# Two-layer transformer with pooling, compressed and windowed sparse attention, and cross-attention

A Trainium2 kernel in Tile, and a series of changes to it. Each change is traced through the code, then its result is given.

The kernel keeps the residual stream as eight [128, 512] tiles `self.x[k]` and passes it through two layers of feed-forward, mixing (pooling in layer 0, `nsa` in layer 1), cross-attention and feed-forward. `Stream` loads fp32 weights into `wraw` tiles, and ScalarE and VectorE (with GpSimd for odd tiles during `nsa`) split them into a high and a low F32R half, so that `mm3` reaches near-fp32 products with three matmuls. In `nsa` the 64 units (group, head, query block) run as a software pipeline: `begin` computes a unit's softmax, and `before` and `after` do its transposes and value products `LAG` trips later, with the next group's projections as filler. Attention tiles share slots by tag: `b2` has 35 during `nsa`, `b8` has 3, and PSUM has eight banks under tag `ps`. Tile derives the semaphores from the tiles' reads and writes, and `take` asserts that weights are asked for in the order in which they were packed.

## The inputs

The reference program's inputs, by name, type and shape:

~~~text
x: float32 [1, 512, 1024]
mem: float32 [1, 256, 1024]
ffn1_norm: float32 [2, 1024]
ffn1_w_in: float32 [2, 1024, 5632]
ffn1_w_out: float32 [2, 2816, 1024]
mix_norm: float32 [2, 1024]
xattn_norm: float32 [2, 1024]
mem_norm: float32 [2, 1024]
xattn_w_q: float32 [2, 1024, 1024]
xattn_w_kv: float32 [2, 1024, 2048]
xattn_w_o: float32 [2, 1024, 1024]
ffn2_norm: float32 [2, 1024]
ffn2_w_in: float32 [2, 1024, 5632]
ffn2_w_out: float32 [2, 2816, 1024]
pool_w: float32 [1, 4, 256, 256]
pool_b: float32 [1, 1024]
pool_scale: float32 [1, 1024]
nsa_w_in: float32 [1, 1024, 2608]
nsa_cmp_pos: float32 [1, 2, 32, 64]
nsa_cmp_w1: float32 [1, 2, 2048, 256]
nsa_cmp_w2: float32 [1, 2, 256, 64]
nsa_w_o: float32 [1, 1024, 1024]
gla_w_in: float32 [0, 1024, 3088]
gla_w_gate_up: float32 [0, 16, 512]
gla_b_gate: float32 [0, 512]
gla_norm: float32 [0, 256]
gla_w_o: float32 [0, 1024, 1024]
conv_w_in: float32 [0, 1024, 2048]
conv_b_in: float32 [0, 2048]
conv_dw: float32 [0, 31, 1024]
conv_b_dw: float32 [0, 1024]
conv_ln_g: float32 [0, 1024]
conv_ln_b: float32 [0, 1024]
conv_w_out: float32 [0, 1024, 1024]
conv_b_out: float32 [0, 1024]
final_norm: float32 [1024]
~~~

## The kernel

This version passes the check below. Parts that the changes do not touch are left out, as marked.

~~~python
import numpy as np
import concourse.bass as bass
import concourse.tile as tile
from concourse import mybir
from concourse.masks import make_identity, make_causal_mask
F32 = mybir.dt.float32
F32R = mybir.dt.float32r
BF16 = mybir.dt.bfloat16
AF = mybir.ActivationFunctionType
ALU = mybir.AluOpType
AX = mybir.AxisListType
P = 128
D = 1024
S = 512
NMEM = 256
DK = D // P
DFF = 2816
FK = DFF // P
NT = S // P
DEPTH = 2
EPS = 1e-6
NEG = -1e30
POOL_WINDOWS = (2, 4, 8, 16)
XH = 4
XDH = D // XH
NG = 4
NR = 4
DH = 64
KVW = NG * DH
NCMP = 31
CB = 32
HID = 256
COL_KC = D
COL_VC = D + KVW
COL_KS = D + 2 * KVW
COL_VS = D + 3 * KVW
COL_KW = D + 4 * KVW
COL_VW = D + 5 * KVW
COL_GT = D + 6 * KVW
WT = 512
LAG = 3
FILL = ([0, 0, 3, 6, 9, 14, 16, 17, 18, 20, 22, 24, 24, 24, 24, 24],
        [2, 4, 6, 8, 10, 12, 14, 16, 18, 21, 24, 26, 28, 32, 36, 40],
        [2, 4, 6, 8, 10, 12, 14, 16, 18, 21, 24, 26, 28, 32, 36, 40])
VECS = ["ffn1_norm/0", "ffn1_norm/1", "mix_norm/0", "mix_norm/1", "xattn_norm/0", "xattn_norm/1",
        "mem_norm/0", "mem_norm/1", "ffn2_norm/0", "ffn2_norm/1", "pool_b/0", "pool_scale/0", "final_norm"]
def segs_first(outs, k0, k1):
    for k in range(k0, k1):
        for name, c0 in outs:
            yield (name, k * P, c0, P)
def segs_dense(outs, k0=0, k1=DK):
    for name, c0 in outs:
        for k in range(k0, k1):
            yield (name, k * P, c0, P)
def cols(name, c0, n):
    return [(name, c0 + m * P) for m in range(n)]
def ffn_outs(f, l):
    return [(f"{f}_w_in/{l}", gu * DFF + i * P) for i in range(FK) for gu in range(2)]
def segs_ffn(f, l):
    outs = ffn_outs(f, l)
    yield from segs_first(outs[:4], 0, DK)
    yield from segs_dense(outs[4:])
    yield from segs_dense(cols(f"{f}_w_out/{l}", 0, DK), 0, FK)
def segs_memk(l, hd):
    yield from segs_dense(cols(f"xattn_w_kv/{l}", hd * XDH, 2))
def segs_memv(l):
    for half in range(2):
        for k in range(DK):
            yield (f"xattn_w_kv/{l}", k * P, D + half * 512, 512)
def segs_xattn(l):
    q, o = cols(f"xattn_w_q/{l}", 0, DK), cols(f"xattn_w_o/{l}", 0, DK)
    yield from segs_first(q[:4], 0, DK)
    yield from segs_dense(q[4:])
    yield from segs_first(o[:4], 0, DK)
    yield from segs_dense(o[4:])
def segs_pool():
    for g in range(4):
        for m in range(2):
            for k in range(2):
                yield ("pool_w", g * 256 + k * P, m * P, P)
W_NSA = "nsa_w_in/0"
def segs_nsa_v(br):
    for k in range(DK):
        yield (W_NSA, k * P, COL_VW if br else COL_VS, KVW + 48 * br)
def segs_nsa_w1(kv):
    for c in range(16):
        yield ("nsa_cmp_w1", kv * 2048 + c * P, 0, HID)
def segs_nsa_w2(kv):
    for c in range(2):
        yield ("nsa_cmp_w2", kv * 256 + c * P, 0, P)
def segs_nsa_k(g):
    yield from segs_dense([("nsa_w_k", g * P)])
def segs_nsa_q(g, c):
    yield from segs_dense(cols(W_NSA, g * 256 + c * P, 1))
def segs_nsa_fill(g):
    if g < NG - 1:
        yield from segs_nsa_k(g + 1)
        yield from segs_nsa_q(g + 1, 0)
        yield from segs_nsa_q(g + 1, 1)
    else:
        yield from segs_memk(1, 0)
    if g > 0:
        yield from segs_dense(cols("nsa_w_o/0", 0, DK), 2 * g - 2, 2 * g)
    if g == NG - 1:
        yield from segs_memk(1, 1)
NSA_START = "AAK" * 8 + "QQQQtQQQQWBBBB0BBRBBRBBR1BBRBBRBBRRRV"
def segs_nsa():
    yield from segs_nsa_v(0)
    yield from segs_dense(cols(W_NSA, COL_KC, 2))
    yield from segs_dense(cols(W_NSA, COL_VC, 2))
    yield from segs_nsa_v(1)
    parts = {"A": segs_nsa_w1(0), "K": segs_nsa_k(0), "Q": segs_nsa_q(0, 0), "W": segs_nsa_w2(0),
             "B": segs_nsa_w1(1), "R": segs_nsa_q(0, 1), "V": segs_nsa_w2(1)}
    for c in NSA_START:
        if c in "WV":
            yield from parts[c]
        elif c in parts:
            yield next(parts[c])
    for g in range(NG):
        yield from segs_nsa_fill(g)
    yield from segs_memk(1, 2)
    yield from segs_memk(1, 3)
    yield from segs_memv(1)
    yield from segs_dense(cols("nsa_w_o/0", 0, DK), 6, 8)
def all_segs():
    for l in range(DEPTH):
        yield from segs_ffn("ffn1", l)
        if l == 0:
# ... lines 129 to 131 left out
            yield from segs_pool()
        else:
            yield from segs_nsa()
        yield from segs_xattn(l)
        yield from segs_ffn("ffn2", l)
def plan():
# ... lines 138 to 145 left out
    tiles.append((cur, off, n))
    return tiles, off + P * n
TILES, WTOTAL = plan()
class Stream:
    RAW, HL, AHEAD = 4, 5, 3
    def __init__(self, nc, dram, raw_pool, hl_pool):
        self.nc, self.dram, self.raw_pool, self.hl_pool = nc, dram, raw_pool, hl_pool
        self.where = [(t, j) for t, (segs, _, _) in enumerate(TILES) for j in range(len(segs))]
        self.pos = 0
        self.raw, self.hl = [], []
        self.use_pool = False
    def load(self, n):
        while len(self.raw) < min(n, len(TILES)):
            _, off, w = TILES[len(self.raw)]
            r = self.raw_pool.tile([P, WT], F32, name="wraw")
            self.nc.sync.dma_start(r[:, :w], bass.AP(tensor=self.dram.tensor, offset=self.dram.offset + off,
                                                     ap=[[w, P], [1, w]]))
            self.raw.append(r)
    def split(self, n):
        while len(self.hl) < min(n, len(TILES)):
            self.load(len(self.hl) + self.RAW)
            t = len(self.hl)
            w = TILES[t][2]
            self.hl.append(self.hl_pool.tile([P, 2, WT], F32R, name="whl"))
            self.nc.scalar.copy(self.hl[t][:, 0, :w], self.raw[t][:, :w])
            if t > 0:
                self.low(t - 1)
            if t == len(TILES) - 1:
                self.low(t)
    def low(self, t):
        w, hl = TILES[t][2], self.hl[t]
        eng = self.nc.gpsimd if self.use_pool and t % 2 else self.nc.vector
        eng.tensor_sub(hl[:, 1, :w], self.raw[t][:, :w], hl[:, 0, :w].bitcast(F32))
    def take(self, *seg):
        t, j = self.where[self.pos]
        segs = TILES[t][0]
        assert segs[j] == seg, (segs[j], seg)
        if j == 0:
            self.split(t + self.AHEAD + 1)
        self.pos += 1
        c = sum(s[3] for s in segs[:j])
        hl = self.hl[t]
        return hl[:, 0, c:c + seg[3]], hl[:, 1, c:c + seg[3]]
class Kernel:
    def __init__(self, tc, xT, memT, wts, vecs, pos, out):
        self.tc, self.nc = tc, tc.nc
        self.xT, self.memT, self.wts, self.vecs, self.posd, self.out = xT, memT, wts, vecs, pos, out
    def mm3(self, ps, a, b, start, stop):
        mm = self.nc.tensor.matmul
        mm(ps, a[0], b[0], start=start, stop=False)
        mm(ps, a[0], b[1], start=False, stop=False)
        mm(ps, a[1], b[0], start=False, stop=stop)
    def mm4(self, ps, a, b, start, stop, **kw):
        mm = self.nc.tensor.matmul
        mm(ps, a, b[0], start=start, stop=False, **kw)
        mm(ps, a, b[1], start=False, stop=stop, **kw)
    def split(self, hl, src):
        self.nc.scalar.copy(hl[0], src)
        self.nc.vector.tensor_sub(hl[1], src, hl[0].bitcast(F32))
    def bank(self, name="ps"):
        return self.psum.tile([P, 512], F32, name=name, tag="ps")
    def tmp(self, name, n=512):
        return self.tmps.tile([P, n], F32, name=name, tag="tmp")
    def vec(self, name, k):
        i = VECS.index(name) * DK + k
        return self.vecsb[:, i:i + 1]
    def vecs_of(self, name):
        i = VECS.index(name) * DK
        return self.vecsb[:, i:i + DK]
    def run(self):
        tc, nc = self.tc, self.nc
        pool = tc.tile_pool
        with pool(name="const", bufs=1) as const, pool(name="tmps", bufs=5) as self.tmps, \
                pool(name="small", bufs=4) as self.small, pool(name="bc", bufs=1) as self.bc, \
                pool(name="xg", bufs=DK) as self.xgp, \
                pool(name="raw", bufs=Stream.RAW) as rawp, pool(name="hl", bufs=Stream.HL) as hlp, \
                pool(name="psum", bufs=8, space=bass.MemoryType.PSUM) as self.psum:
            self.const = const
            self.ws = Stream(nc, self.wts, rawp, hlp)
            self.identf = const.tile([P, P], F32, name="identf")
            make_identity(nc, self.identf)
            self.ones = const.tile([P, 1], F32, name="ones")
            nc.gpsimd.memset(self.ones, 1.0)
            self.eps = const.tile([P, 1], F32, name="eps")
            nc.gpsimd.memset(self.eps, EPS)
            warm = const.tile([P, 1], F32, name="warm")
            nc.scalar.activation(warm, self.eps, AF.Silu)
            self.vecsb = const.tile([P, len(VECS) * DK], F32, name="vecsb")
            nc.scalar.dma_start(self.vecsb, self.vecs)
            self.x = [const.tile([P, S], F32, name=f"x{k}") for k in range(DK)]
            self.xg = [None] * DK
            for k in range(DK):
                nc.sync.dma_start(self.x[k], self.xT[:, k, :])
                self.ws.load(min(k + 1, Stream.RAW))
            self.ffn("ffn1", 0, None, opening=True, mid=self.mem_prep(0))
            self.n_b2 = 28
            with pool(name="att0", bufs=1, reuse_waits="tile") as self.att:
                self.mem_and_pool("xattn_norm/0")
                self.xattn(0, "ffn2_norm/0")
            self.ffn("ffn2", 0, "ffn1_norm/1")
            self.ffn("ffn1", 1, "mix_norm/1")
            self.n_b2 = 35
            with pool(name="att1", bufs=1, reuse_waits="tile") as self.att:
                self.nsa("xattn_norm/1")
                self.xattn(1, "ffn2_norm/1")
            self.ffn("ffn2", 1, None, final=True)
            assert self.ws.pos == len(self.ws.where)
    def b2(self, name, dtype=F32R):
        return self.att.tile([P, S], dtype, name=name, tag="b2", bufs=self.n_b2)
    def b4(self, name):
        return self.att.tile([P, 2, S], F32R, name=name, tag="b4", bufs=4)
    def b8(self, name):
        return self.att.tile([P, 4 * S], F32R, name=name, tag="b8", bufs=3)
    def pair(self, name):
        return self.b2(name), self.b2(name)
    def gained(self, k, g):
        nc = self.nc
        t = self.xgp.tile([P, 2, S], F32R, name="xg")
        gc = self.vec(g, k)
        nc.scalar.activation(t[:, 0, :], self.x[k], AF.Copy, scale=gc)
        nc.vector.scalar_tensor_tensor(t[:, 1, :], self.x[k], gc, t[:, 0, :].bitcast(F32),
                                       op0=ALU.mult, op1=ALU.subtract)
        self.xg[k] = (t[:, 0, :], t[:, 1, :])
    def squared(self, k, eng=None):
        nc = self.nc
        if k == 0:
            self.sqsum = self.bc.tile([P, S], F32, name="sqsum")
            nc.scalar.activation(self.sqsum, self.x[k], AF.Square)
        else:
            sq = self.tmp("sq")
            nc.scalar.activation(sq, self.x[k], AF.Square)
            (eng or nc.vector).tensor_add(self.sqsum, self.sqsum, sq)
    def stage_x(self, k, g, eng=None):
        if g is not None:
            if k == 0:
                self.xg = [None] * DK
            self.gained(k, g)
        self.squared(k, eng)
    def rms_cols(self, sums, nt, tag):
# ... lines 285 to 290 left out
        sd = self.small.tile([P, nt], F32, name="sd")
        nc.scalar.activation(sd, ps[:, :nt], AF.Sqrt, bias=self.eps, scale=1.0 / D)
        rcol = self.small.tile([P, nt], F32, name="rcol" + tag, bufs=1 if tag else 2)
        nc.vector.reciprocal(rcol, sd)
        return rcol
    def spread(self, rcol, nt):
        pb = self.bank("psb")
        for i in range(nt):
            self.nc.tensor.transpose(pb[:, i * P:(i + 1) * P], rcol[:, i:i + 1].to_broadcast([P, P]), self.identf)
        return pb[:, :nt * P]
    def norm_a(self):
        self.rcol = self.rms_cols([self.sqsum], NT, "")
    def norm_b(self):
        self.rbc = self.bc.tile([P, S], F32, name="rbc")
        self.nc.scalar.copy(self.rbc, self.spread(self.rcol, NT))
    def first(self, pss, outs, xs, k0=0, k1=DK, hooks=None):
        for k in range(k0, k1):
            if hooks and k in hooks:
                hooks[k]()
            for ps, (name, c0) in zip(pss, outs):
                self.mm3(ps, self.ws.take(name, k * P, c0, P), xs[k], k == 0, k == DK - 1)
    def dense_steps(self, ps, out, xs, k0=0, k1=DK):
        for k in range(k0, k1):
            w = self.ws.take(out[0], k * P, out[1], P)
            self.mm3(ps, w, xs[k], k == k0, k == k1 - 1)
            if k < k1 - 1:
                yield
    def dense(self, ps, out, xs, k0=0, k1=DK):
        for _ in self.dense_steps(ps, out, xs, k0, k1):
            pass
    def ffn(self, f, l, gnext, opening=False, mid=(), final=False):
        nc = self.nc
        mid = iter(mid)
        with self.tc.tile_pool(name="ht", bufs=FK, reuse_waits="tile") as htp:
            hT = []
            def act(psg, psu):
# ... lines 327 to 331 left out
                h = htp.tile([P, 2, S], F32R, name="hT")
# ... lines 333 to 368 left out
    def stage_out(self, k):
# ... lines 370 to 377 left out
        y = self.xgp.tile([P, S], F32, name="y", tag="xg")
        nc.scalar.activation(y, self.x[k], AF.Copy, scale=self.vec("final_norm", k))
        self.y.append(y)
        if k == DK - 1:
            row = self.spread(self.rms_cols([self.sqsum, sq], NT, ""), NT)
            rbc = self.bc.tile([P, S], F32, name="rbc")
# ... lines 384 to 391 left out
    def mem_prep(self, l):
        nc = self.nc
        self.mg = []
        for k2 in range(DK // 2):
            t = self.xgp.tile([P, 2, 2, NMEM], F32R, name="mg", tag="xg")
# ... lines 397 to 404 left out
            if l == 0:
                sq = self.tmp("sq")
                nc.scalar.activation(sq, m.rearrange("p b n -> p (b n)"), AF.Square)
                if k2 == 0:
                    msum = self.bc.tile([P, NMEM], F32, name="msum")
# ... lines 410 to 414 left out
        if l == 0:
            self.mcol = self.rms_cols([msum], NMEM // P, "m")
            yield
            self.mbc = self.bc.tile([P, NMEM], F32, name="mbc")
            nc.scalar.copy(self.mbc, self.spread(self.mcol, NMEM // P))
            yield
    def mem_k(self, l, hd):
# ... lines 422 to 432 left out
        nc.vector.tensor_mul(kf, ps.rearrange("p (c n) -> p c n", n=NMEM),
                             self.mbc[:, None, :].to_broadcast([P, 2, NMEM]))
        self.kT.append(tuple(t[:, hd % 2] for t in self.kpair))
        self.split(self.kT[hd], kf)
        yield
    def mem_v(self, l):
        nc = self.nc
        self.v = [[], []]
        for half in range(2):
# ... lines 442 to 449 left out
            for kt in range(2):
                v = self.pair("v")
                mc = self.mcol[:, kt:kt + 1]
                nc.scalar.activation(v[0], ps[kt], AF.Copy, scale=mc)
                nc.vector.scalar_tensor_tensor(v[1], ps[kt], mc, v[0].bitcast(F32), op0=ALU.mult, op1=ALU.subtract)
                self.v[kt].append(v)
            yield
    PAD = 16
    def pool_sums(self, k):
        nc, att = self.nc, self.att
        W = self.PAD + S
        win = POOL_WINDOWS[k // 2]
        eng = nc.gpsimd if win > 4 else nc.vector
        h = att.tile([P, W], F32, name="hp", bufs=4)
        eng.memset(h[:, :self.PAD], 0.0)
        eng.tensor_mul(h[:, self.PAD:], self.x[k], self.rbc)
        s, d = h, 1
        while d < win:
            s2 = att.tile([P, W], F32, name="hs", bufs=4) if win > 4 else self.b8("hn").bitcast(F32)[:, :W]
            lo = 2 * d - 1
            eng.tensor_add(s2[:, lo:], s[:, lo:], s[:, lo - d:W - d])
            s, d = s2, 2 * d
        return h[:, self.PAD:], s[:, self.PAD:]
    def pool_means(self, k, h, s, rc):
        nc = self.nc
        win = POOL_WINDOWS[k // 2]
        p = self.tmp("pp")
        nc.vector.scalar_tensor_tensor(p, s, 1.0 / win, h, op0=ALU.mult, op1=ALU.subtract)
        n = win - 1
        fx = self.small.tile([P, self.PAD], F32, name="fx")
        nc.vector.tensor_mul(fx[:, :n], s[:, :n], rc[:, :n])
        nc.vector.tensor_sub(p[:, :n], fx[:, :n], h[:, :n])
        t = self.pair("pm")
        gc = self.vec("mix_norm/0", k)
        nc.scalar.activation(t[0], p, AF.Copy, scale=gc)
        nc.vector.scalar_tensor_tensor(t[1], p, gc, t[0].bitcast(F32), op0=ALU.mult, op1=ALU.subtract)
        return t
    def mem_and_pool(self, gnext):
        nc = self.nc
        rc = self.const.tile([P, self.PAD], F32, name="rc")
        nc.gpsimd.iota(rc, pattern=[[1, self.PAD]], base=1, channel_multiplier=0,
                       allow_small_or_imprecise_dtypes=True)
        nc.vector.reciprocal(rc, rc)
        bs = self.const.tile([P, DK], F32, name="bs")
        nc.vector.tensor_mul(bs, self.vecs_of("pool_b/0"), self.vecs_of("pool_scale/0"))
        sums, prep = {}, {}
        def means(k):
            prep[k] = self.pool_means(k, *sums.pop(k), rc)
        def near(k):
            sums[k] = self.pool_sums(k)
            means(k)
        def far(k):
            sums[k] = self.pool_sums(k)
        hooks = {16: [self.norm_a], 22: [self.norm_b, lambda: far(4), lambda: far(5), lambda: near(0)],
                 32: [lambda: near(1), lambda: far(6)], 42: [lambda: means(4), lambda: far(7)], 48: [lambda: near(2)],
# ... lines 505 to 512 left out
        for g in range(4):
            for m in range(2):
                ps = self.bank("psp")
                for k in range(2):
                    w = self.ws.take("pool_w", g * 256 + k * P, m * P, P)
                    self.mm3(ps, w, prep[2 * g + k], k == 0, k == 1)
                c = 2 * g + m
                y = self.tmp("y")
                nc.scalar.activation(y, ps, AF.Identity, bias=bs[:, c:c + 1], scale=self.vec("pool_scale/0", c))
                nc.vector.tensor_add(self.x[c], self.x[c], y)
                self.stage_x(c, gnext, nc.gpsimd if c < 6 else None)
    def xattn(self, l, gnext):
        nc = self.nc
        q, oT, prs, pTs = [None] * DK, [], {}, {}
        rq = self.small.tile([P, NT], F32, name="rq", bufs=2)
        def norm():
            self.norm_a()
            nc.vector.tensor_scalar(rq, self.rcol, XDH ** -0.5, None, op0=ALU.mult)
        qouts, oouts = cols(f"xattn_w_q/{l}", 0, DK), cols(f"xattn_w_o/{l}", 0, DK)
        def qsplit(c, ps):
            q[c] = self.pair("q")
            self.split(q[c], ps)
        def proj(c):
            ps = self.bank("psq")
            self.dense(ps, qouts[c], self.xg)
            qsplit(c, ps)
        def scores(hd):
            pr = []
            sums = self.small.tile([P, NT], F32, name="sums")
            for i2 in range(2):
                ps = self.bank("pss").rearrange("p (b n) -> p b n", b=2)
                for b in range(2):
                    i = 2 * i2 + b
                    for dc in range(2):
                        a = tuple(t[:, i * P:(i + 1) * P] for t in q[2 * hd + dc])
                        self.mm3(ps[:, b, :], a, tuple(t[:, dc, :] for t in self.kT[hd]), dc == 0, dc == 1)
                mx = self.small.tile([P, 2], F32, name="mx")
                nc.vector.tensor_reduce(mx, ps, axis=AX.X, op=ALU.max)
                nm = self.small.tile([P, 2], F32, name="nm")
                nc.vector.scalar_tensor_tensor(nm, mx, -1.0, rq[:, 2 * i2:2 * i2 + 2], op0=ALU.mult, op1=ALU.mult)
# ... lines 553 to 559 left out
        def normalised(hd):
            pr, sums = prs[hd]
            nc.vector.reciprocal(sums, sums)
            for i in range(NT):
                nc.gpsimd.tensor_scalar(pr[i], pr[i], sums[:, i:i + 1], 1.0, op0=ALU.mult, op1=ALU.mult)
        def transposed(hd):
            pr = prs[hd][0]
            pT = self.b8("pTx").rearrange("p (k l n) -> p k l n", k=2, l=2)
            for kb in range(2):
                ps = self.bank("pst")
                for i in range(NT):
                    nc.tensor.transpose(ps[:, i * P:(i + 1) * P], pr[i][:, kb * P:(kb + 1) * P], self.identf)
                self.split((pT[:, kb, 0, :], pT[:, kb, 1, :]), ps)
            pTs[hd] = pT
# ... lines 574 to 584 left out
        def finish(m, ps):
            nc.vector.tensor_add(self.x[m], self.x[m], ps)
            self.stage_x(m, gnext)
# ... lines 588 to 619 left out
            self.dense(ps, oouts[m], oT)
            finish(m, ps)
    def nsa(self, gnext):
        nc, small, att = self.nc, self.small, self.att
        xg = self.xg
        self.ws.use_pool = True
        rqs = att.tile([P, 2, NT], F32, name="rqs")
        rq, nrq = rqs[:, 0], rqs[:, 1]
        def norm():
            self.norm_a()
            nc.vector.tensor_scalar(rq, self.rcol, DH ** -0.5, None, op0=ALU.mult)
            nc.vector.tensor_scalar(nrq, self.rcol, -DH ** -0.5, None, op0=ALU.mult)
        identb = att.tile([P, P], BF16, name="identb")
        make_identity(nc, identb)
        maskd = att.tile([P, S], BF16, name="maskd")
        nc.gpsimd.memset(maskd, 0.0)
        make_causal_mask(nc, maskd[:, S - P:], NEG)
        maskc = att.tile([P, S], BF16, name="maskc")
        nc.gpsimd.memset(maskc, 0.0)
        for r in range(NR):
            m = maskc[r * CB:(r + 1) * CB, :]
            nc.gpsimd.affine_select(out=m, in_=m, compare_op=ALU.is_ge, fill=NEG, base=-(CB - 1),
                                    pattern=[[1, S]], channel_multiplier=-(CB // 2))
        anyv = att.tile([P, 1], F32, name="anyv")
        nc.gpsimd.memset(anyv, 1.0)
        nc.gpsimd.affine_select(out=anyv, in_=anyv, compare_op=ALU.is_ge, fill=0.0, base=-(CB - 1),
                                pattern=[[0, 1]], channel_multiplier=1)
        bmask = att.tile([P, NR], F32, name="bmask")
        nc.gpsimd.memset(bmask, 1.0)
        nc.gpsimd.affine_select(out=bmask, in_=bmask, compare_op=ALU.is_ge, fill=0.0, base=0,
                                pattern=[[-CB, NR]], channel_multiplier=1)
        nc.gpsimd.affine_select(out=bmask, in_=bmask, compare_op=ALU.is_ge, fill=0.0, base=CB - 1,
                                pattern=[[CB, NR]], channel_multiplier=-1)
        pos = att.tile([P, 2, 32], F32, name="pos")
        nc.sync.dma_start(pos, self.posd)
        gt = att.tile([P, NT, 48], F32, name="gates")
        ZC = (NR - 1) * CB
        kcz = [self.b2("kcz")[:, :2 * (ZC + P)].rearrange("p (l m) -> p l m", l=2) for _ in range(NG)]
        for t in kcz:
            nc.gpsimd.memset(t.bitcast(F32), 0.0)
        v = [[], []]
        def vproj(br, hooks):
            n = KVW + 48 * br
            ps = [self.bank("psv") for _ in range(NT)]
            for k in range(DK):
                if k in hooks:
                    hooks[k]()
                wv = self.ws.take(W_NSA, k * P, COL_VW if br else COL_VS, n)
                for i in range(NT):
                    self.mm3(ps[i][:, :n], tuple(t[:, i * P:(i + 1) * P] for t in xg[k]), wv, k == 0, k == DK - 1)
            for i in range(NT):
                rc = self.rcol[:, i:i + 1]
                pv = ps[i][:, :KVW].rearrange("p (g d) -> p g d", g=NG)
                t = self.b2("nv").rearrange("p (g d) -> p g d", g=NG)
                vh, vl = t[:, :, :DH], t[:, :, DH:]
                nc.scalar.activation(vh, pv, AF.Copy, scale=rc)
                nc.vector.scalar_tensor_tensor(vl, pv, rc, vh.bitcast(F32), op0=ALU.mult, op1=ALU.subtract)
                if br:
                    nc.scalar.activation(gt[:, i, :], ps[i][:, KVW:n], AF.Sigmoid, scale=rc)
                v[br].append(t)
        def blocks(kv):
            kc = [self.b8("kc").rearrange("p (c n) -> p c n", c=16) for _ in range(2)]
            for pr in range(2):
                ps = self.bank("psc")
                self.dense(ps, (W_NSA, (COL_VC if kv else COL_KC) + pr * P), xg)
                kf = self.tmp("kf")
                nc.vector.tensor_mul(kf, ps, self.rbc)
                for b in range(2):
                    g = 2 * pr + b
                    blk = self.tmp("blk")
                    nc.gpsimd.memset(blk, 0.0)
                    blk3 = blk.rearrange("p (c n) -> p c n", n=CB)
                    half = slice(b * 64, (b + 1) * 64)
                    src = kf[half].rearrange("p (n c q) -> p q c n", q=2, c=8)
                    for q in range(2):
                        for n0 in range(2):
                            nc.vector.tensor_add(
                                blk3[q * 64:(q + 1) * 64, n0 * 8:(n0 + 1) * 8, :NCMP], src[:, q, :, n0:n0 + NCMP],
                                pos[half, kv, n0 * 16 + q:(n0 + 1) * 16:2][:, :, None].to_broadcast([64, 8, NCMP]))
                    self.split([t[:, :, g * CB:(g + 1) * CB] for t in kc], blk3)
            return kc
        hids = {}
        def hidden(kv, kc):
            ps = self.bank("psh")
            for c in range(16):
                w1 = self.ws.take("nsa_cmp_w1", kv * 2048 + c * P, 0, HID)
                self.mm3(ps[:, :HID], [t[:, c, :] for t in kc], w1, c == 0, c == 15)
                if c < 15:
                    yield
            hid = self.tmp("hid")
            nc.scalar.activation(hid[:, :HID], ps[:, :HID], AF.Gelu_apprx_tanh)
            hids[kv] = hid
            yield
        def hidden_t(hid):
            pt = self.bank("pst")
            for c in range(2):
                nc.tensor.transpose(pt[:, c * P:(c + 1) * P], hid[:, c * P:(c + 1) * P], self.identf)
            return pt[:, :HID]
        def w2(kv):
            return [self.ws.take("nsa_cmp_w2", kv * 256 + c * P, 0, P) for c in range(2)]
        def cmp_k_hidden(hid):
            hT = self.pair("hidT")
            self.split([t[:, :HID] for t in hT], hidden_t(hid))
            return hT
        def cmp_k(hT):
            ps = self.bank("psk")
            for c, w in enumerate(w2(0)):
                self.mm3(ps[:, :P], w, [t[:, c * P:(c + 1) * P] for t in hT], c == 0, c == 1)
            for g in range(NG):
                self.split([kcz[g][:, hl, ZC:ZC + CB] for hl in range(2)], ps[:, g * CB:(g + 1) * CB])
        vz = []
        def cmp_v_hidden(hid):
            hR = [self.b8("hR").rearrange("p (u m) -> p u m", m=P)[:, :2 * NG, :] for _ in range(2)]
            src = hidden_t(hid).rearrange("p (u n) -> p u n", n=CB)[:, :, None, :].to_broadcast([P, 2 * NG, NR, CB])
            self.split([t.rearrange("p u (r n) -> p u r n", n=CB) for t in hR], src)
            return hR
        def cmp_v(hR, w):
            w = [[t[:, None, :].to_broadcast([P, 2, P]) for t in wc] for wc in w]
            for g2 in range(2):
                ps = self.bank("psv").rearrange("p (g a n) -> p g a n", g=2, a=2)
                for b in range(2):
                    for c in range(2):
                        self.mm3(ps[:, b], [t[:, c * NG + 2 * g2 + b, :] for t in hR], w[c], c == 0, c == 1)
                for b in range(2):
                    vm = self.tmp("vm").rearrange("p (r d) -> p r d", r=NR * 2)[:, :NR, :]
                    nc.vector.tensor_mul(vm, ps[:, b, 0, None, :DH].to_broadcast([P, NR, DH]),
                                         bmask[:, :, None].to_broadcast([P, NR, DH]))
                    t = self.b2("vz").rearrange("p (r d) -> p r d", r=NR)
                    self.split((t[:, :, :DH], t[:, :, DH:]), vm)
                    vz.append(t)
        kst, qst, oT = {}, {}, {}
        def kproj(g):
            ps = self.bank("psk")
            yield from self.dense_steps(ps, ("nsa_w_k", g * P), xg)
            kf = self.tmp("kf")
            nc.vector.tensor_mul(kf, ps, self.rbc)
            t = [self.b4("kst") for _ in range(2)]
            for br in range(2):
                src = kf[br * 64:(br + 1) * 64]
                for r0 in (0, 64):
                    self.split([a[r0:r0 + 64, br, :] for a in t], src)
            kst[g] = t
            yield
        def qproj(g, cs=(0, 1)):
            for c in cs:
                ps = self.bank("psq")
                yield from self.dense_steps(ps, (W_NSA, g * 256 + c * P), xg)
                for b in range(2):
                    t = self.b2("qst")
                    self.split((t[b * 64:(b + 1) * 64], t[(1 - b) * 64:(2 - b) * 64]), ps[b * 64:(b + 1) * 64])
                    qst[g, 2 * c + b] = t
                yield
        def wo(k0, k1, last):
            for m, out in enumerate(cols("nsa_w_o/0", 0, DK)):
                ps = self.bank("psy")
                yield from self.dense_steps(ps, out, oT, k0, k1)
                nc.vector.tensor_add(self.x[m], self.x[m], ps)
                if last:
                    self.stage_x(m, gnext)
                yield
# ... lines 780 to 801 left out
        def cmp_softmax(sc):
# ... lines 803 to 805 left out
            mx = small.tile([P, NT * NR], F32, name="mxc", bufs=2)
# ... lines 807 to 814 left out
        def cmp_normalised(g, t):
            t3 = t.rearrange("p (u n) -> p u n", n=CB)
            sm = small.tile([P, NT * NR], F32, name="smc", bufs=2)
            nc.vector.tensor_reduce(sm, t3, axis=AX.X, op=ALU.add)
            nc.vector.reciprocal(sm, sm)
            sm4 = sm.rearrange("p (i r) -> p i r", i=NT)
            nc.vector.tensor_mul(sm4, sm4, gt[:, :, g * 12:(g + 1) * 12:3])
            nc.vector.tensor_mul(t3, t3, sm[:, :, None].to_broadcast([P, NT * NR, CB]))
        def cmp_transposed(t):
            pt = self.bank("pst")
            for i in range(NT):
                nc.tensor.transpose(pt[:, i * P:(i + 1) * P], t[:, i * P:(i + 1) * P], self.identf)
            pT = self.pair("pTc")
            self.split(pT, pt)
            return pT
        def softmax(g, r, i):
            nk = (i + 1) * P
            if i < 2:
                both = self.bank("pss").rearrange("p (b n) -> p b n", b=2)
                ps = [both[:, 0], both[:, 1]]
                p2 = self.b2("pr", F32).rearrange("p (b n) -> p b n", b=2)
                pr = [p2[:, 0], p2[:, 1]]
            else:
                ps = [self.bank("pss") for _ in range(2)]
                pr = [self.b2("pr", F32) for _ in range(2)]
            mx = small.tile([P, 2], F32, name="mxn")
            sums = small.tile([P, 2], F32, name="smn")
            q = qst[g, r][:, i * P:(i + 1) * P]
            if i < 2:
                self.mm4(both[:, :, :nk], q, [t[:, :, :nk] for t in kst[g]], True, True)
            for br in range(2):
                if i >= 2:
                    self.mm4(ps[br][:, :nk], q, [t[:, br, :nk] for t in kst[g]], True, True)
                nc.vector.tensor_tensor_reduce(out=pr[br][:, :nk], in0=ps[br][:, :nk], in1=maskd[:, S - nk:],
                                               scale=nrq[:, i:i + 1], scalar=3e38, op0=ALU.add, op1=ALU.min,
                                               accum_out=mx[:, br:br + 1])
            for br in range(2):
                nc.scalar.activation(pr[br][:, :nk], pr[br][:, :nk], AF.Exp, bias=mx[:, br:br + 1], scale=-1.0,
                                     accum_out=sums[:, br:br + 1])
            return pr, sums
        def normalised(g, r, i, pr, sums):
            nk = (i + 1) * P
            h = g * NR + r
            nc.vector.reciprocal(sums, sums)
            for br in range(2):
                nc.gpsimd.tensor_scalar(pr[br][:, :nk], pr[br][:, :nk], sums[:, br:br + 1],
                                        gt[:, i, h * 3 + 1 + br:h * 3 + 2 + br], op0=ALU.mult, op1=ALU.mult)
        def transposed(i, pr, pT):
            for br in range(2):
                pt = self.bank("pst")
                for j in range(i + 1):
                    nc.tensor.transpose(pt[:, j * P:(j + 1) * P], pr[br][:, j * P:(j + 1) * P], self.identf)
                src = pt[:, :(i + 1) * P].rearrange("p (j n) -> p j n", n=P)
                c0 = (i % 2) * P
                self.split([pT[br][:, hl, :i + 1, c0:c0 + P] for hl in range(2)], src)
        def values(g, r, i2, pTc, pT, ps):
            c0 = i2 * 256
            for hl in range(2):
                nc.tensor.matmul(ps[:, c0:c0 + 256], vz[g][:, r, :], pTc[hl][:, c0:c0 + 256], start=hl == 0, stop=False)
            for br in range(2):
                for j in range(2 * i2 + 2):
                    for hl in range(2):
                        nc.tensor.matmul(ps[:, c0:c0 + 256], v[br][j][:, g, :], pT[br][:, hl, j, :],
                                         start=False, stop=br == 1 and j == 2 * i2 + 1 and hl == 1)
        of = [None]
        def output(g, r, ps):
            h = g * NR + r
            b = h % 2
            if b == 0:
                of[0] = self.tmp("of")
            lo = self.tmp("lo")
            nc.scalar.copy(lo[0:64], ps[64:P])
            nc.vector.tensor_add(of[0][b * 64:(b + 1) * 64], ps[0:64], lo[0:64])
            if b:
                oT[h // 2] = self.pair("oT")
                self.split(oT[h // 2], of[0])
        units = [(g, r, i) for g in range(NG) for r in range(NR) for i in range(NT)]
        pr, pTc, pso, pT, cmps = {}, {}, {}, {}, {}
        def begin(u):
            if 0 <= u - 1 < len(units):
                normalised(*units[u - 1], *pr[u - 1])
            if u < len(units):
                pr[u] = softmax(*units[u])
        def probs(i2):
            if i2 == 0:
                t = self.b8("pT0").rearrange("p (b l j n) -> p b l j n", b=2, l=2, j=2)
                pT[i2] = [t[:, 0], t[:, 1]]
            else:
                pT[i2] = [self.b8("pT1").rearrange("p (l j n) -> p l j n", l=2, j=NT) for _ in range(2)]
            for t in pT[i2]:
                nc.gpsimd.memset(t[:, :, 2 * i2 + 1, :P].bitcast(F32), 0.0)
        def before(u):
            g, r, i = units[u - LAG]
            if i // 2 not in pT:
                probs(i // 2)
            transposed(i, pr.pop(u - LAG)[0], pT[i // 2])
        def after(u):
            g, r, i = units[u - LAG]
            if i == 0:
                pso[g, r] = self.bank("pso")
            halves = {1: () if u - LAG == 1 else (0,), 3: (0, 1) if u - LAG == 3 else (1,)}.get(i, ())
            for i2 in halves:
                values(g, r, i2, pTc[g], pT[i2], pso[g, r])
            if i == NT - 1:
                output(g, r, pso[g, r])
        def cmp_step(g, n):
            if n == 0:
                cmps[g] = cmp_scores(g)
            elif n == 1:
                cmps[g] = cmp_softmax(cmps[g])
            elif n == 2:
                cmp_normalised(g, cmps[g])
            elif n == 3:
                pTc[g] = cmp_transposed(cmps[g])
        vproj(0, {3: norm, 6: self.norm_b})
        kc = blocks(0)
        kc2 = blocks(1)
        vproj(1, {})
        nc.vector.tensor_mul(gt[:, 0, 0:48:3], gt[:, 0, 0:48:3], anyv.to_broadcast([P, 16]))
        parts = {"A": hidden(0, kc), "K": kproj(0), "Q": qproj(0, (0,)), "B": hidden(1, kc2), "R": qproj(0, (1,))}
        for c in NSA_START:
            if c in parts:
                next(parts[c])
            elif c == "t":
                hT = cmp_k_hidden(hids[0])
            elif c == "W":
                cmp_k(hT)
            elif c == "V":
                w2v = w2(1)
            else:
                begin(int(c))
        for u, (g, r, i) in enumerate(units):
            j = r * NT + i
            if j == 0:
                steps = fill(g)
                n_fill = sum(1 for _ in segs_nsa_fill(g))
                done = 0
            if u >= LAG:
                before(u)
            if u > 1:
                begin(u)
            if g == 0 and 2 <= u < 6:
                cmp_step(0, u - 2)
                if u == 2:
                    hR = cmp_v_hidden(hids[1])
                elif u == 3:
                    cmp_v(hR, w2v)
            if g < NG - 1 and j >= 12:
                cmp_step(g + 1, j - 12)
            upto = n_fill * (j + 1) // 16
            if g < NG - 1:
                upto = FILL[g][j]
            for _ in range(upto - done):
                next(steps)
            done = upto
            if j == 15:
                for _ in steps:
                    pass
            if u >= LAG:
                after(u)
        steps = (s for hd in (2, 3) for s in self.mem_k(1, hd))
        for u in range(len(units), len(units) + LAG):
            before(u)
            begin(u)
            for _ in range(32 // LAG):
                next(steps)
            after(u)
        for _ in steps:
            pass
        for _ in self.mem_v(1):
            pass
        self.ws.use_pool = False
        for _ in wo(6, 8, True):
            pass
def pack(inputs):
    mats = {}
# ... lines 991 to 999 left out
    mats["nsa_cmp_w1"] = np.asarray(inputs["nsa_cmp_w1"])[0].reshape(2 * 2048, HID)
    w2 = np.asarray(inputs["nsa_cmp_w2"])[0].reshape(2 * HID, DH)
    mats["nsa_cmp_w2"] = np.concatenate([w2, w2], axis=1)
    wts = np.empty(WTOTAL, np.float32)
    for segs, off, w in TILES:
# ... lines 1005 to 1010 left out
    for i, v in enumerate(VECS):
        name, _, l = v.partition("/")
        a = np.asarray(inputs[name])
        vecs[:, i, :] = (a[int(l)] if l else a).reshape(DK, P).T
    pos = np.asarray(inputs["nsa_cmp_pos"])[0].transpose(2, 0, 1)
    pos = np.concatenate([pos, pos], axis=0)
    xT = np.asarray(inputs["x"])[0].reshape(S, DK, P).transpose(2, 1, 0)
    memT = np.asarray(inputs["mem"])[0].reshape(NMEM, DK, P).transpose(2, 1, 0)
    arrays = {"xT": xT, "memT": memT, "wts": wts, "vecs": vecs.reshape(P, len(VECS) * DK), "pos": pos}
    return {k: np.ascontiguousarray(a) for k, a in arrays.items()}
def kernel(**inputs):
    import concourse.bacc as bacc
    from concourse.bass_utils import run_bass_kernel_spmd
    nc = bacc.Bacc("TRN2", target_bir_lowering=False, num_devices=1)
    arrays = pack(inputs)
    aps = {n: nc.dram_tensor(n, a.shape, mybir.dt.from_np(a.dtype), kind="ExternalInput").ap()
           for n, a in arrays.items()}
    out = nc.dram_tensor("out", (P, DK, S), F32, kind="ExternalOutput").ap()
    with tile.TileContext(nc) as tc:
        Kernel(tc, aps["xT"], aps["memT"], aps["wts"], aps["vecs"], aps["pos"], out).run()
    r = run_bass_kernel_spmd(nc, [arrays], core_ids=[0])
    o = r.results[0]["out"]
    return np.ascontiguousarray(o.transpose(2, 1, 0).reshape(1, S, D))
~~~

## The check

Each version is built for the chip and then run in the instruction-level simulator with its race detector on. The run must end, and the outputs must be finite and agree with the reference within bounds. A version can fail by a data race (a PSUM bank conflict among them), a semaphore race, a deadlock, NaN or inf, wrong values, a read of memory that it has not written, or a refusal by the build. The simulator fills memory that was never written with NaN and refuses most reads of bytes that still belong to an earlier tile. Tile gives a tile its slot at its first write; tiles of one tag take their slots in the order in which the code first writes them, while other ready work may be reordered; a deadlock over slots is found when the kernel is built.

## Change 1, to the kernel above

~~~diff
--- before.py
+++ after.py
@@ -623,17 +623,14 @@
         nc, small, att = self.nc, self.small, self.att
         xg = self.xg
         self.ws.use_pool = True
-        rqs = att.tile([P, 2, NT], F32, name="rqs")
-        rq, nrq = rqs[:, 0], rqs[:, 1]
+        rq = att.tile([P, NT], F32, name="rqn")
         def norm():
             self.norm_a()
             nc.vector.tensor_scalar(rq, self.rcol, DH ** -0.5, None, op0=ALU.mult)
-            nc.vector.tensor_scalar(nrq, self.rcol, -DH ** -0.5, None, op0=ALU.mult)
         identb = att.tile([P, P], BF16, name="identb")
         make_identity(nc, identb)
-        maskd = att.tile([P, S], BF16, name="maskd")
-        nc.gpsimd.memset(maskd, 0.0)
-        make_causal_mask(nc, maskd[:, S - P:], NEG)
+        maskd = att.tile([P, P], BF16, name="maskd")
+        make_causal_mask(nc, maskd, NEG)
         maskc = att.tile([P, S], BF16, name="maskc")
         nc.gpsimd.memset(maskc, 0.0)
         for r in range(NR):
@@ -841,16 +838,20 @@
             sums = small.tile([P, 2], F32, name="smn")
             q = qst[g, r][:, i * P:(i + 1) * P]
             if i < 2:
-                self.mm4(both[:, :, :nk], q, [t[:, :, :nk] for t in kst[g]], True, True)
+                self.mm4(both[:, :, :nk], q, [t[:, :, :nk] for t in kst[g]], True, False)
             for br in range(2):
                 if i >= 2:
-                    self.mm4(ps[br][:, :nk], q, [t[:, br, :nk] for t in kst[g]], True, True)
-                nc.vector.tensor_tensor_reduce(out=pr[br][:, :nk], in0=ps[br][:, :nk], in1=maskd[:, S - nk:],
-                                               scale=nrq[:, i:i + 1], scalar=3e38, op0=ALU.add, op1=ALU.min,
-                                               accum_out=mx[:, br:br + 1])
+                    self.mm4(ps[br][:, :nk], q, [t[:, br, :nk] for t in kst[g]], True, False)
+                nc.tensor.matmul(ps[br][:, i * P:nk], identb, maskd, start=False, stop=i >= 2 or br == 1)
+            if i < 2:
+                nc.vector.tensor_reduce(mx, both[:, :, :nk], axis=AX.X, op=ALU.max)
+            else:
+                for br in range(2):
+                    nc.vector.tensor_reduce(mx[:, br:br + 1], ps[br][:, :nk], axis=AX.X, op=ALU.max)
+            nc.vector.tensor_scalar(mx, mx, rq[:, i:i + 1], -1.0, op0=ALU.mult, op1=ALU.mult)
             for br in range(2):
-                nc.scalar.activation(pr[br][:, :nk], pr[br][:, :nk], AF.Exp, bias=mx[:, br:br + 1], scale=-1.0,
-                                     accum_out=sums[:, br:br + 1])
+                nc.scalar.activation(pr[br][:, :nk], ps[br][:, :nk], AF.Exp, bias=mx[:, br:br + 1],
+                                     scale=rq[:, i:i + 1], accum_out=sums[:, br:br + 1])
             return pr, sums
         def normalised(g, r, i, pr, sums):
             nk = (i + 1) * P
~~~

The change moves the causal mask of `softmax` into PSUM through an `identb` by `maskd` matmul, takes the maximum with `tensor_reduce`, and lets the Exp read `ps` with scale `rq` instead of reading `pr`. Two things are to be checked: whether each masked `ps` region is a properly opened and closed accumulation group when read, and whether bias `mx` and scale `rq` give the same probabilities as before.

`mm4` opens each group with `start=True`. For `i < 2` it writes `both[:, :, :nk]`, two halves of one 512-column bank; for `i >= 2` each `ps[br]` has its own bank. The mask matmul has `start=False` and covers the 128 columns from `i * P` to `nk`, which `mm4` has just written, so it adds there (the Trainium skill, "PSUM — Partial Sum Buffer"). Its `stop` is true per bank for `i >= 2`, and at `br == 1`, the shared bank's last write, for `i < 2`. Both reducers stand after these writes. `identb` returns `maskd` itself, because the other 127 products of a sum are finite zeros: `NEG` is -1e30.

The old code formed t = -rq(s + m), took its minimum and computed exp(min t - t). Now `tensor_scalar` turns the maximum into `mx` = -rq·max(s + m), and the Exp computes exp(rq(s + m) + mx). `rq` is the reciprocal of a square root times 1/8, hence positive, so min t equals `mx` and the probabilities agree. Columns before `i * P` formerly received a zero mask and now receive none.

Verdict: it passes the check.

Result: the version passed the check.

## Change 2, on top of change 1

~~~diff
--- before.py
+++ after.py
@@ -38,8 +38,8 @@
 COL_VW = D + 5 * KVW
 COL_GT = D + 6 * KVW
 WT = 512
-LAG = 3
-FILL = ([0, 0, 3, 6, 9, 14, 16, 17, 18, 20, 22, 24, 24, 24, 24, 24],
+LAG = 2
+FILL = ([0, 0, 4, 8, 12, 15, 16, 17, 18, 20, 22, 24, 24, 24, 24, 24],
         [2, 4, 6, 8, 10, 12, 14, 16, 18, 21, 24, 26, 28, 32, 36, 40],
         [2, 4, 6, 8, 10, 12, 14, 16, 18, 21, 24, 26, 28, 32, 36, 40])
 VECS = ["ffn1_norm/0", "ffn1_norm/1", "mix_norm/0", "mix_norm/1", "xattn_norm/0", "xattn_norm/1",
@@ -103,19 +103,18 @@
         yield from segs_dense(cols("nsa_w_o/0", 0, DK), 2 * g - 2, 2 * g)
     if g == NG - 1:
         yield from segs_memk(1, 1)
-NSA_START = "AAK" * 8 + "QQQQtQQQQWBBBB0BBRBBRBBR1BBRBBRBBRRRV"
 def segs_nsa():
     yield from segs_nsa_v(0)
     yield from segs_dense(cols(W_NSA, COL_KC, 2))
     yield from segs_dense(cols(W_NSA, COL_VC, 2))
     yield from segs_nsa_v(1)
-    parts = {"A": segs_nsa_w1(0), "K": segs_nsa_k(0), "Q": segs_nsa_q(0, 0), "W": segs_nsa_w2(0),
-             "B": segs_nsa_w1(1), "R": segs_nsa_q(0, 1), "V": segs_nsa_w2(1)}
-    for c in NSA_START:
-        if c in "WV":
-            yield from parts[c]
-        elif c in parts:
-            yield next(parts[c])
+    yield from segs_nsa_w1(0)
+    yield from segs_nsa_k(0)
+    yield from segs_nsa_q(0, 0)
+    yield from segs_nsa_w2(0)
+    yield from segs_nsa_w1(1)
+    yield from segs_nsa_q(0, 1)
+    yield from segs_nsa_w2(1)
     for g in range(NG):
         yield from segs_nsa_fill(g)
     yield from segs_memk(1, 2)
@@ -461,7 +460,7 @@
         win = POOL_WINDOWS[k // 2]
         eng = nc.gpsimd if win > 4 else nc.vector
         h = att.tile([P, W], F32, name="hp", bufs=4)
-        eng.memset(h[:, :self.PAD], 0.0)
+        nc.gpsimd.memset(h[:, :self.PAD], 0.0)
         eng.tensor_mul(h[:, self.PAD:], self.x[k], self.rbc)
         s, d = h, 1
         while d < win:
@@ -495,6 +494,7 @@
         sums, prep = {}, {}
         def means(k):
             prep[k] = self.pool_means(k, *sums.pop(k), rc)
+            nc.scalar.activation(self.x[k], self.x[k], AF.Identity, bias=bs[:, k:k + 1])
         def near(k):
             sums[k] = self.pool_sums(k)
             means(k)
@@ -517,9 +517,8 @@
                     w = self.ws.take("pool_w", g * 256 + k * P, m * P, P)
                     self.mm3(ps, w, prep[2 * g + k], k == 0, k == 1)
                 c = 2 * g + m
-                y = self.tmp("y")
-                nc.scalar.activation(y, ps, AF.Identity, bias=bs[:, c:c + 1], scale=self.vec("pool_scale/0", c))
-                nc.vector.tensor_add(self.x[c], self.x[c], y)
+                nc.vector.scalar_tensor_tensor(self.x[c], ps, self.vec("pool_scale/0", c), self.x[c],
+                                               op0=ALU.mult, op1=ALU.add)
                 self.stage_x(c, gnext, nc.gpsimd if c < 6 else None)
     def xattn(self, l, gnext):
         nc = self.nc
@@ -695,18 +694,14 @@
                                 pos[half, kv, n0 * 16 + q:(n0 + 1) * 16:2][:, :, None].to_broadcast([64, 8, NCMP]))
                     self.split([t[:, :, g * CB:(g + 1) * CB] for t in kc], blk3)
             return kc
-        hids = {}
         def hidden(kv, kc):
             ps = self.bank("psh")
             for c in range(16):
                 w1 = self.ws.take("nsa_cmp_w1", kv * 2048 + c * P, 0, HID)
                 self.mm3(ps[:, :HID], [t[:, c, :] for t in kc], w1, c == 0, c == 15)
-                if c < 15:
-                    yield
             hid = self.tmp("hid")
             nc.scalar.activation(hid[:, :HID], ps[:, :HID], AF.Gelu_apprx_tanh)
-            hids[kv] = hid
-            yield
+            return hid
         def hidden_t(hid):
             pt = self.bank("pst")
             for c in range(2):
@@ -890,24 +885,14 @@
                 oT[h // 2] = self.pair("oT")
                 self.split(oT[h // 2], of[0])
         units = [(g, r, i) for g in range(NG) for r in range(NR) for i in range(NT)]
-        pr, pTc, pso, pT, cmps = {}, {}, {}, {}, {}
+        pr, pTc, pso, pT, cmps = {}, {}, {}, [], {}
         def begin(u):
             if 0 <= u - 1 < len(units):
                 normalised(*units[u - 1], *pr[u - 1])
             if u < len(units):
                 pr[u] = softmax(*units[u])
-        def probs(i2):
-            if i2 == 0:
-                t = self.b8("pT0").rearrange("p (b l j n) -> p b l j n", b=2, l=2, j=2)
-                pT[i2] = [t[:, 0], t[:, 1]]
-            else:
-                pT[i2] = [self.b8("pT1").rearrange("p (l j n) -> p l j n", l=2, j=NT) for _ in range(2)]
-            for t in pT[i2]:
-                nc.gpsimd.memset(t[:, :, 2 * i2 + 1, :P].bitcast(F32), 0.0)
         def before(u):
             g, r, i = units[u - LAG]
-            if i // 2 not in pT:
-                probs(i // 2)
             transposed(i, pr.pop(u - LAG)[0], pT[i // 2])
         def after(u):
             g, r, i = units[u - LAG]
@@ -932,18 +917,26 @@
         kc2 = blocks(1)
         vproj(1, {})
         nc.vector.tensor_mul(gt[:, 0, 0:48:3], gt[:, 0, 0:48:3], anyv.to_broadcast([P, 16]))
-        parts = {"A": hidden(0, kc), "K": kproj(0), "Q": qproj(0, (0,)), "B": hidden(1, kc2), "R": qproj(0, (1,))}
-        for c in NSA_START:
-            if c in parts:
-                next(parts[c])
-            elif c == "t":
-                hT = cmp_k_hidden(hids[0])
-            elif c == "W":
-                cmp_k(hT)
-            elif c == "V":
-                w2v = w2(1)
-            else:
-                begin(int(c))
+        hid = hidden(0, kc)
+        for _ in kproj(0):
+            pass
+        hT = cmp_k_hidden(hid)
+        for _ in qproj(0, (0,)):
+            pass
+        cmp_k(hT)
+        begin(0)
+        hid = hidden(1, kc2)
+        begin(1)
+        for _ in qproj(0, (1,)):
+            pass
+        w2v = w2(1)
+        hR = cmp_v_hidden(hid)
+        t = self.b8("pT0").rearrange("p (b l j n) -> p b l j n", b=2, l=2, j=2)
+        pT += [[t[:, 0], t[:, 1]],
+               [self.b8("pT1").rearrange("p (l j n) -> p l j n", l=2, j=NT) for _ in range(2)]]
+        for i2 in range(2):
+            for br in range(2):
+                nc.gpsimd.memset(pT[i2][br][:, :, 2 * i2 + 1, :P].bitcast(F32), 0.0)
         for u, (g, r, i) in enumerate(units):
             j = r * NT + i
             if j == 0:
@@ -956,9 +949,7 @@
                 begin(u)
             if g == 0 and 2 <= u < 6:
                 cmp_step(0, u - 2)
-                if u == 2:
-                    hR = cmp_v_hidden(hids[1])
-                elif u == 3:
+                if u == 3:
                     cmp_v(hR, w2v)
             if g < NG - 1 and j >= 12:
                 cmp_step(g + 1, j - 12)
~~~

The change sets `LAG` to 2, runs the `nsa` prologue in sequence with `pT` allocated up front, moves a memset to GpSimd, and folds the pool bias into `self.x`. Two things are to be checked: whether the `pT1` memsets can get `b8` slots while `hR` awaits `cmp_v`, and whether `segs_nsa` lists weights in the order in which `take` asks for them.

The two `hR` tiles and `pT0` fill the three `b8` slots once `hidden(1, kc2)` has read its `kc` tiles. The two `pT1` memsets on GpSimd therefore wait for the last readers of `hR`, the matmuls of `cmp_v` at `u == 3`. Until then `before(2)` and `before(3)` handle units 0 and 1, whose `i // 2` is 0, and write `pT0` only. `cmp_v` reads `hR`, `w2v` and `bmask`, none fed by `pT1`, and `normalised`, also on GpSimd, is ready work that may be placed ahead of a waiting memset. Unit 2 is the first to touch `pT1`, in `before(4)`, after `cmp_v` in the code. The first `values` is for unit 3 at `u` = 5, below the `cmp_step(0, 3)` that sets `pTc[0]`. In the pool part `means(k)` adds `bs` after `pool_sums(k)` has read `self.x[k]` and before the matmuls that read `prep[k]`, so each sum keeps its three terms.

`segs_nsa` now lists, after `segs_nsa_v(1)`, w1(0) with 16 segments, k(0) 8, q(0, 0) 8, w2(0) 2, w1(1) 16, q(0, 1) 8 and w2(1) 2. The prologue runs `hidden(0, kc)`, `kproj(0)`, `qproj(0, (0,))`, `cmp_k(hT)`, `hidden(1, kc2)`, `qproj(0, (1,))` and `w2(1)`, each to its end and with those counts. `cmp_k_hidden` and `begin` take no weight, so the assert in `take` holds.

Verdict: it passes the check.

Result: the version passed the check.

## Change 3, to the kernel above

~~~diff
--- before.py
+++ after.py
@@ -495,6 +495,7 @@
         sums, prep = {}, {}
         def means(k):
             prep[k] = self.pool_means(k, *sums.pop(k), rc)
+            nc.scalar.activation(self.x[k], self.x[k], AF.Identity, bias=bs[:, k:k + 1])
         def near(k):
             sums[k] = self.pool_sums(k)
             means(k)
@@ -517,9 +518,8 @@
                     w = self.ws.take("pool_w", g * 256 + k * P, m * P, P)
                     self.mm3(ps, w, prep[2 * g + k], k == 0, k == 1)
                 c = 2 * g + m
-                y = self.tmp("y")
-                nc.scalar.activation(y, ps, AF.Identity, bias=bs[:, c:c + 1], scale=self.vec("pool_scale/0", c))
-                nc.vector.tensor_add(self.x[c], self.x[c], y)
+                nc.vector.scalar_tensor_tensor(self.x[c], ps, self.vec("pool_scale/0", c), self.x[c],
+                                               op0=ALU.mult, op1=ALU.add)
                 self.stage_x(c, gnext, nc.gpsimd if c < 6 else None)
     def xattn(self, l, gnext):
         nc = self.nc
~~~

The change adds `bs` to `self.x[k]` in `means` and replaces the activation and add after the pool matmul with one `scalar_tensor_tensor` into `self.x[c]`. Two things are to be checked: whether every read of `self.x[k]` that needs the value without bias precedes the in-place addition, and whether each `self.x[c]` receives `bs` exactly once before `stage_x` reads it.

`pool_sums(k)` reads the residual in one line, `eng.tensor_mul(h[:, self.PAD:], self.x[k], self.rbc)`, and only for its own k, since the windows run along the free dimension. `means(k)` starts from `sums.pop(k)`, the pair that `pool_sums(k)` returned, so that read is traced first in `near` and `far` alike. `pool_means` reads `h` and `s`, separate tiles. The new ScalarE `activation` follows, and Tile makes its write wait for the GpSimd or VectorE read of the same tile. `norm_a` reads `sqsum`, not `self.x[k]`.

The pool loop reads `prep[2 * g + k]`, keys 0 to 7, and `means` sets `prep[k]` on the line above the addition. `c = 2 * g + m` names the same two keys within each `g`, so `self.x[c]` has its bias before its `scalar_tensor_tensor`. `pop` removes the entry, so one `pool_sums` result serves one addition. The instruction forms ps·scale + (x + bs), where the old pair formed x + (ps·scale + bs). These differ in fp32 rounding only. `stage_x` stands behind it and reads the finished sum.

Verdict: it passes the check.

Result: the version passed the check.

## Change 4, on top of change 1

~~~diff
--- before.py
+++ after.py
@@ -495,6 +495,7 @@
         sums, prep = {}, {}
         def means(k):
             prep[k] = self.pool_means(k, *sums.pop(k), rc)
+            nc.scalar.activation(self.x[k], self.x[k], AF.Identity, bias=bs[:, k:k + 1])
         def near(k):
             sums[k] = self.pool_sums(k)
             means(k)
@@ -517,9 +518,8 @@
                     w = self.ws.take("pool_w", g * 256 + k * P, m * P, P)
                     self.mm3(ps, w, prep[2 * g + k], k == 0, k == 1)
                 c = 2 * g + m
-                y = self.tmp("y")
-                nc.scalar.activation(y, ps, AF.Identity, bias=bs[:, c:c + 1], scale=self.vec("pool_scale/0", c))
-                nc.vector.tensor_add(self.x[c], self.x[c], y)
+                nc.vector.scalar_tensor_tensor(self.x[c], ps, self.vec("pool_scale/0", c), self.x[c],
+                                               op0=ALU.mult, op1=ALU.add)
                 self.stage_x(c, gnext, nc.gpsimd if c < 6 else None)
     def xattn(self, l, gnext):
         nc = self.nc
~~~

The change adds `bs` to `self.x[k]` on ScalarE inside `means` and merges the pool output's scaling and residual addition into one `scalar_tensor_tensor` reading `ps`. Two things are to be checked: whether `pool_sums` has read each `self.x[k]` before the in-place addition changes it, and whether the merged instruction with the earlier `bs` addition equals the former scale, bias and residual sum.

`far(4)` is called in hook 22 and `means(4)` in hook 42, while `near(0)` calls `pool_sums(0)` and `means(0)` back to back. In both forms `means(k)` pops `sums[k]`, which exists only once `pool_sums(k)` has been traced with its `eng.tensor_mul(h[:, self.PAD:], self.x[k], self.rbc)`. Everything after that multiplication works on `h`, `s` and their sums. The ScalarE `activation` overwrites `self.x[k]` later in the code, so Tile holds it for the earlier read, on GpSimd for windows 8 and 16 and on VectorE for 2 and 4. No other k reads that tile in `pool_sums`.

`bs` is `pool_b` times `pool_scale`. The old code computed ps·scale + bs into `y` and added `y` to x; the new one computes x + bs in `means`, then ps·scale plus that. The terms are the same three. The matmuls of group g read `prep[2 * g]` and `prep[2 * g + 1]`, so `means` has run for both values of `c` before either `scalar_tensor_tensor`. That instruction has one tensor input in PSUM, `ps`, as the Trainium skill, "PSUM — Partial Sum Buffer", allows for VectorE.

Verdict: it passes the check.

Result: the version passed the check.

## Change 5, on top of change 2

~~~diff
--- before.py
+++ after.py
@@ -1018,7 +1018,7 @@
     aps = {n: nc.dram_tensor(n, a.shape, mybir.dt.from_np(a.dtype), kind="ExternalInput").ap()
            for n, a in arrays.items()}
     out = nc.dram_tensor("out", (P, DK, S), F32, kind="ExternalOutput").ap()
-    with tile.TileContext(nc) as tc:
+    with tile.TileContext(nc) as tc, tc.manual_schedule():
         Kernel(tc, aps["xT"], aps["memT"], aps["wts"], aps["vecs"], aps["pos"], out).run()
     r = run_bass_kernel_spmd(nc, [arrays], core_ids=[0])
     o = r.results[0]["out"]
~~~

The change enters `tc.manual_schedule()` around the whole kernel, so instructions are issued in the order in which the code writes them. Two things are to be checked: whether the second `kc` tile of `blocks(1)` can get its `b8` slot without holding back work that `hidden(0, kc)` needs, and whether the `pT1` memsets can get theirs without holding back work that `cmp_v` needs.

`b8` has 3 slots. The `kc` tiles of `blocks(0)` hold two, with `hidden(0, kc)` as last reader, and the `nc.scalar.copy` of the first `split` in `blocks(1)` takes the third. That split's `nc.vector.tensor_sub` first writes the second `kc` and needs a fourth, so VectorE stops. ScalarE's copy of the next `blk` needs `tensor_add`s queued behind it, so ScalarE stops too. From here no `whl` tile gets its high half and no even tile its `low`. The four `wraw` slots end with tiles whose copy or `low` never runs, and the next load on SP waits. `Stream` has split three tiles ahead, but 8 · 128 + 8 · 304 = 3456 columns, at least 7 tiles, precede `hidden(0, kc)`. TensorE never reaches it, and no slot frees.

The `pT1` memsets form a second circle. GpSimd waits there for `hR`, freed by `cmp_v`; TensorE must first transpose unit 1, whose `normalised` is behind those memsets. `blocks(1)` stands earlier in the code, so its circle is met first.

Verdict: it deadlocks.

Result: the version deadlocked.

~~~text
DeadlockException: Deadlock detected!
Tile wraw_10057 (needed by I-10058, InstDMACopy from kernel.py::160) is waiting for a slot of tag 'wraw' (without tag= or offset=, a tile's tag is its name) of pool 'raw' (bufs=4); all of that tag's slots are held by wraw_10004, wraw_10021, wraw_9949, wraw_9966.
Tile kc_10002 (needed by I-10047, InstTensorTensor from kernel.py::203) is waiting for a slot of tag 'b8' of pool 'att1' (bufs=3); all of that tag's slots are held by kc_10001, kc_9893, kc_9894.
If the tiles on a line above must be live at the same time, raise bufs= for their tag or give some of them another tag.
  line 1021, in kernel: with tile.TileContext(nc) as tc, tc.manual_schedule():
~~~

## Change 6, on top of change 2

~~~diff
--- before.py
+++ after.py
@@ -38,8 +38,8 @@
 COL_VW = D + 5 * KVW
 COL_GT = D + 6 * KVW
 WT = 512
-LAG = 2
-FILL = ([0, 0, 4, 8, 12, 15, 16, 17, 18, 20, 22, 24, 24, 24, 24, 24],
+LAG = 3
+FILL = ([0, 0, 3, 6, 9, 14, 16, 17, 18, 20, 22, 24, 24, 24, 24, 24],
         [2, 4, 6, 8, 10, 12, 14, 16, 18, 21, 24, 26, 28, 32, 36, 40],
         [2, 4, 6, 8, 10, 12, 14, 16, 18, 21, 24, 26, 28, 32, 36, 40])
 VECS = ["ffn1_norm/0", "ffn1_norm/1", "mix_norm/0", "mix_norm/1", "xattn_norm/0", "xattn_norm/1",
~~~

The change raises `LAG` from 2 to 3 and puts a matching first row in `FILL`, so each unit's transposes and values come one unit later. Two things are to be checked: whether the `b2` slots suffice for the additional `pr` tiles in flight, and whether `pT`, `pTc` and `vz` are ready and not yet overwritten when `values` reads them.

`before(u)` transposes unit u - 3 ahead of the softmax of unit u, so `pr` holds three units: one `b2` tile for `i` 0 or 1, two for 2 or 3, at most 2 + 2 + 1 = 5 where two units gave 4. At group 1, `j` = 11, the others are `nv` 8, `vz` 3 for groups 1 to 3, `kcz` 2 for groups still to be scored, `qst` 6, `oT` 6 and `pTc` 2, which is 27. The sum is 32 of `n_b2` = 35. At `j` = 15 there is one `kcz` and one `qst` less and a second `pTc` pair, again 32.

Unit 1 reaches `after` at `u` = 4, where `u - LAG == 1` gives no halves. Unit 3 reaches it at `u` = 6 and reads both halves. `cmp_v` has filled the four `vz` at `u` = 3, `cmp_step(0, 3)` has set `pTc[0]` at `u` = 5, and units 0 to 3 have filled `pT`. The `pT1` memsets get their slots when `cmp_v` releases `hR` at `u` = 3, before unit 2's transposes in `before(5)`. Unit 4 overwrites `pT[0]` in `before(7)`, after `values`.

Verdict: it passes the check.

Result: the version passed the check.

## Change 7, to the kernel above

~~~diff
--- before.py
+++ after.py
@@ -38,8 +38,8 @@
 COL_VW = D + 5 * KVW
 COL_GT = D + 6 * KVW
 WT = 512
-LAG = 3
-FILL = ([0, 0, 3, 6, 9, 14, 16, 17, 18, 20, 22, 24, 24, 24, 24, 24],
+LAG = 2
+FILL = ([0, 0, 4, 8, 12, 15, 16, 17, 18, 20, 22, 24, 24, 24, 24, 24],
         [2, 4, 6, 8, 10, 12, 14, 16, 18, 21, 24, 26, 28, 32, 36, 40],
         [2, 4, 6, 8, 10, 12, 14, 16, 18, 21, 24, 26, 28, 32, 36, 40])
 VECS = ["ffn1_norm/0", "ffn1_norm/1", "mix_norm/0", "mix_norm/1", "xattn_norm/0", "xattn_norm/1",
~~~

The change lowers `LAG` from 3 to 2 and adjusts the first row of `FILL`, so `before` and `after` handle each unit one step earlier. Two things are to be checked: whether `pT0`, `hR` and `pT1` can take the three `b8` slots in their new first-write order, and whether `pTc[0]` and `vz` exist when `after` first calls `values`.

The four `kc` tiles come first under `b8`: `hidden(0, kc)` frees two of the three slots, the second tile of `kc2` takes one, and one remains. `NSA_START` has 16 letters B, so `hidden(1, kc2)` is issued in full before the unit loop. With `LAG = 2`, `before(2)` handles unit 0 and `probs(0)` makes `pT0` the next first write, in the remaining slot. Later in that trip `cmp_v_hidden` writes two `hR` tiles, in the slots that `kc2` leaves. `cmp_v` reads `hR` last, at `u` = 3. Unit 2 calls `probs(1)` in `before(4)`, so both `pT1` slots are freed by work that stands earlier and needs no `pT1`.

`after(3)` handles unit 1, whose entry in `halves` is empty because `u - LAG == 1`; unit 2 has no entry. The first `values` is for unit 3 at `u` = 5. In that trip `cmp_step(0, 3)` stands above `after(u)` and sets `pTc[0]`, and `cmp_v` appended four `vz` at `u` = 3. Unit 4 overwrites `pT[0]` only in `before(6)`, after `values` has read it.

Verdict: it passes the check.

Result: the version passed the check.
